# A change to a kernel

A Trainium2 kernel in raw Bass. Each change is traced through the code before it is run; then its result is given, and at the end why.

## The inputs

From the reference program:

~~~python
D_MODEL = 1024
BATCH = 1
SEQ = 256
DEPTH = 2
GROUP_WIDTH = D_MODEL // 4
HEAD_DIM = 64
N_FOX_HEADS = GROUP_WIDTH // HEAD_DIM
N_DIL_HEADS = GROUP_WIDTH // HEAD_DIM
N_DIFF_HEADS = GROUP_WIDTH // HEAD_DIM
DIFF_HALF = HEAD_DIM // 2
S5_CH = 16
S5_GROUPS = GROUP_WIDTH // S5_CH
S5_STATE = 64
BLOCK = 128
DIL_PAIRS = ((128, 1), (512, 4), (2048, 16))
REL_BUCKETS = 32
REL_MAX_EXACT = REL_BUCKETS // 2
REL_MAX_DIST = 2048
N_KEYS = 128
N_EXPERTS = N_KEYS * N_KEYS
PEER_HEADS = 8
PEER_TOPK = 16
PEER_QDIM = 256
PEER_CHUNK = 128
RMS_EPS = 1e-6
SPLIT_SIZES = [GROUP_WIDTH, GROUP_WIDTH, GROUP_WIDTH, N_FOX_HEADS,
               GROUP_WIDTH, GROUP_WIDTH, GROUP_WIDTH,
               GROUP_WIDTH, GROUP_WIDTH, GROUP_WIDTH,
               GROUP_WIDTH]
SPLIT_POINTS = [int(v) for v in np.cumsum(SPLIT_SIZES)[:-1]]
IN_WIDTH = int(sum(SPLIT_SIZES))
kernel_name = "hybrid_fox_dilated_diff_s5_peer"
~~~

The reference program's inputs, by name, type and shape:

~~~text
x: float32 [1, 256, 1024]
w_in: float32 [2, 1024, 2564]
b_forget: float32 [2, 4]
w_out: float32 [2, 1024, 1024]
norm_mix: float32 [2, 1024]
norm_ffn: float32 [2, 1024]
fox_q_norm: float32 [2, 64]
fox_k_norm: float32 [2, 64]
dil_q_norm: float32 [2, 64]
dil_k_norm: float32 [2, 64]
diff_q_norm: float32 [2, 32]
diff_k_norm: float32 [2, 32]
diff_lambda: float32 [2, 4, 32]
diff_out_norm: float32 [2, 64]
rel_bias: float32 [32, 8]
s5_a_re: float32 [2, 16, 64]
s5_a_im: float32 [2, 16, 64]
s5_log_dt: float32 [2, 16]
s5_b_re: float32 [2, 16, 64, 16]
s5_b_im: float32 [2, 16, 64, 16]
s5_c_re: float32 [2, 16, 16, 64]
s5_c_im: float32 [2, 16, 16, 64]
s5_d: float32 [2, 16, 16]
s5_glu_w: float32 [2, 256, 256]
s5_glu_b: float32 [2, 256]
peer_wq: float32 [2, 1024, 2048]
peer_keys: float32 [2, 8, 2, 128, 128]
peer_u: float32 [2, 16384, 1024]
peer_v: float32 [2, 16384, 1024]
~~~

## The kernel

This version passes the check below. Parts that the changes do not touch are left out, as marked.

~~~python
import math
from contextlib import ExitStack
import numpy as np
import concourse.bass as bass
from concourse import mybir
ALU = mybir.AluOpType
ACT = mybir.ActivationFunctionType
AX = mybir.AxisListType.X
F32 = mybir.dt.float32
U32 = mybir.dt.uint32
P = 128
D = 1024
SEQ = 256
NB = SEQ // P
DEPTH = 2
KC = D // P
GW = D // 4
HD = 64
NH = GW // HD
DH = HD // 2
S5_G, S5_C, S5_N = 16, 16, 64
NJ = S5_G * S5_N // P
BUCKETS, MAX_EXACT, MAX_DIST = 32, 16, 2048
NK = 128
NE = NK * NK
PH, TOPK = 8, 16
HP = 2 * PH
SLOTS = PH * TOPK
EPS = 1e-6
NEG = -1.0e30
RING_G = 4
RING = 2 * RING_G
# ... lines 33 to 45 stand in the diff
KEY_GROUPS = (2, 0, 1)
KEYS_DONE = (5, 8, 11)
OUT_CUTS = (0, 3, 6, KC)
# ... lines 49 to 51 left out
R_BF = 384
R_LAM = 388
# ... lines 54 to 56 left out
R_W = 1032
# ... lines 58 to 61 left out
C_GAIN = 662
# ... lines 63 to 66 left out
S_CI = S_CR + GW
S_W = S_CI + GW
# ... lines 69 to 81 left out
        self.eng, self.sem, self.n = eng, sem, 0
# ... lines 83 to 86 left out
    def free(self, ins):
        ins.then_inc(self.sem, 1)
        self.n += 1
    def join(self):
        self.eng.wait_ge(self.sem, self.n)
def plan_steps():
    project = [[f"project {k}", f"project {k + 1}"] for k in range(0, KC, 2)]
    start = [["rows 0", "square 0"], ["mean 0"] + project[0], project[1], project[2], ["row"] + project[3] + ["z"]]
    middle = [["s5 in", "lam", "qk sums"],
              ["bu", "qk scale 0"],
              ["keys 0", "turn back 0"],
              ["logits 0", "softmax 0", "turn back 1"],
              ["logits 2", "differ 0", "scan 0"],
              ["weights 0", "keys 1", "softmax 1", "scan 1"],
# ... lines 101 to 119 left out
    def do(names, n):
        for name in names:
            word = name.rsplit(" ", 1)
            if word[-1].isdigit():
# ... lines 124 to 132 stand in the diff
             ["project 0", "project 1", "project 2", "pairs 1", "ids 1"],
             ["project 3", "project 4", "project 5", "pairs 2", "ids 2"],
             ["row", "project 6", "project 7", "pairs 3", "ids 3", "z"]]
# ... lines 136 to 158 left out
def trunk(nc, x_in, w_in, w_out, row_in, gain_ffn, s5_in, glu_w, peer_wq, keys_t, table_u, table_v,
          rel_bias, const_in, bucket_in, out):
    ctx = ExitStack()
    with ctx:
        def sb(name, shape, dt=F32):
            return ctx.enter_context(nc.sbuf_tensor(name, shape, dt))
        def sem(name):
            return ctx.enter_context(nc.semaphore(name))
        ring_u = sb("ring_u", [P, RING, D])
        ring_v = sb("ring_v", [P, RING, D])
        W = sb("W", [P, 16384])
        x = sb("x", [P, NB, D])
        h = sb("h", [P, NB, D])
        hT = sb("hT", [P, KC, P])
        zq = sb("zq", [P, ZQ_W])
        zkv = sb("zkv", [P, NB, KV_W])
        bias = sb("bias", [P, 2 * NH, SEQ])
        cst = sb("cst", [P, C_W])
        row = sb("row", [P, R_W])
        s5t = sb("s5t", [P, 3072])
        glu = sb("glu", [P, 2, GW])
        small = sb("small", [P, 768])
        mags = sb("mags", [P, DEPTH, NJ])
        ids = sb("ids", [P, NB, SLOTS], U32)
# ... lines 183 to 185 left out
        weights = sb("weights", [P, RING])
        diag = sb("diag", [P, RING, P])
        junk = sb("junk", [P, D], mybir.dt.bfloat16)
        win = W[:, WIN_AT:WIN_AT + WIN_SLOTS * IN_W].rearrange("p (k n) -> p k n", n=IN_W)
        wout_v = W[:, 8192:16384].rearrange("p (k n) -> p k n", k=KC)
        wq_slots = [W[:, 8192 + 4096 * i:12288 + 4096 * i].rearrange("p (k n) -> p k n", k=KC) for i in range(2)]
# ... lines 192 to 197 stand in the diff
        ones, causal = cst[:, C_ONE:C_ONE + P], cst[:, C_MASK:C_MASK + P]
        hm2, hm4 = cst[:, C_HM2:C_HM2 + 2], cst[:, C_HM4:C_HM4 + 4]
        mixed = h
        def by(ap, n):
            return ap.rearrange("p (n k) -> p n k", k=n)
        cosT, sinT = by(s5t[:, 0:1024], P), by(s5t[:, 1024:2048], P)
        bT = by(s5t[:, 2048:2560], P)
        cR, cI = s5t[:, 2560:2816], s5t[:, 2816:3072]
        pbuf = by(T[:, 0:1024], SEQ)
        um = by(T[:, 0:1024], P)
        pT = by(T[:, 1024:2048], P)
        qm = T[:, 2048:3072]
# ... lines 210 to 216 stand in the diff
        posf, idf = T[:, 640:768], [T[:, 768:896], T[:, 896:1024]]
        i16, pos = by(T[:, 1024:1280].bitcast(U32), TOPK), by(T[:, 1280:1408].bitcast(U32), TOPK)
        posd = T[:, 1408:1536].bitcast(U32)
        cand = by(T[:, 1536:2048], 2 * P)
        hit = T[:, 2048:2560].rearrange("p (n k a) -> p n k a", k=TOPK, a=TOPK)
        kts, qts, sc2 = by(T[:, 2560:4608], NK), by(T[:, 4608:6656], P), by(T[:, 6656:7168], NK)
        mix_rstd, ffn_rstd = small[:, 8:9], [small[:, 408 + b:409 + b] for b in range(NB)]
        def gain_cols(n, i):
            c0 = C_GAIN + (2 * (n // NB) + i) * KC
# ... lines 226 to 232 stand in the diff
        s5_in_done = [sem(f"s5_in_{n}") for n in range(DEPTH)]
        lines_ps, lines_copied = sem("lines_ps"), sem("lines_copied")
        s5_tabled, s5_out, out_stored = sem("s5_tabled"), sem("s5_out"), sem("out_stored")
        u_in = [sem(f"u_in{i}") for i in range(RING)]
        v_in = [sem(f"v_in{i}") for i in range(RING)]
        dots_done, gelu_done, weights_done, diag_ready, v_used = (
            sem("dots_done"), sem("gelu_done"), sem("weights_done"), sem("diag_ready"), sem("v_used"))
# ... lines 240 to 246 stand in the diff
        sumsq, mean_inv, rstd, h_ready = sem("sumsq"), sem("mean_inv"), sem("rstd"), sem("h_ready")
        rows_ps, rows_dve, rows_act = sem("rows_ps"), sem("rows_dve"), sem("rows_act")
        chunk_used, z_ps, z_dve, z_act = sem("chunk_used"), sem("z_ps"), sem("z_dve"), sem("z_act")
        s5_exp, s5_ang, s5_sin, s5_bx, s5_bt_ps = sem("s5_exp"), sem("s5_ang"), sem("s5_sin"), sem("s5_bx"), sem("s5_bt_ps")
        lam_sum, lam_exp = sem("lam_sum"), sem("lam_exp")
        qk_inv, qk_rstd, qk_ready = sem("qk_inv"), sem("qk_rstd"), sem("qk_ready")
        f_bias, f_ln, f_ready = sem("f_bias"), sem("f_ln"), sem("f_ready")
        keys_ps, keys_ready = sem("keys_ps"), sem("keys_ready")
        logit_ps, logit_max, p_exp, p_ready = sem("logit_ps"), sem("logit_max"), sem("p_exp"), sem("p_ready")
        pT_ps, pT_ready, o_ps, o_used = sem("pT_ps"), sem("pT_ready"), sem("o_ps"), sem("o_used")
        co_inv, co_rstd, co_ready = sem("co_inv"), sem("co_rstd"), sem("co_ready")
        uT_ps, um_ready, bu_ps, bu_used = sem("uT_ps"), sem("um_ready"), sem("bu_ps"), sem("bu_used")
        s5_state, y_ps, y_ready, g_ready = sem("s5_state"), sem("y_ps"), sem("y_ready"), sem("g_ready")
        gT_ps, gT_ready, glu_ps, glu_sum, glu_sig, mixed_ready = (
            sem("gT_ps"), sem("gT_ready"), sem("glu_ps"), sem("glu_sum"), sem("glu_sig"), sem("mixed_ready"))
        gain_ps, mT_ps, mT_dve, mT_act, wo_ps, x_ready = sem("gain_ps"), sem("mT_ps"), sem("mT_dve"), sem("mT_act"), sem("wo_ps"), sem("x_ready")
        qT_ps, qT_ready, sc_ps, sc_used = sem("qT_ps"), sem("qT_ready"), sem("sc_ps"), sem("sc_used")
        best_sub, gate_exp, ids_ready, gates_ready = sem("best_sub"), sem("gate_exp"), sem("ids_ready"), sem("gates_ready")
        K_BANK, Q_BANK = (2, 6, 6), (3, 5, 7)
        def o_at(g):
            return ps[:, 3, 0:256] if g == 1 else ps[:, 7, 256:512]
        plan = plan_steps()
        def walk(steps):
# ... lines 270 to 289 stand in the diff
            for n in range(PASSES):
                layer, b = n // NB, n % NB
# ... lines 292 to 340 stand in the diff
                        continue
                    if n and i >= 2:
# ... lines 343 to 348 stand in the diff
            sp.wait_ge(out_stored, 16 * NB)
        @block.scalar
        def _(a):
            step = Order(a, act_step)
            def phases(_, n):
                a.wait_ge(s5_in_done[n], 16)
                a.activation(small[:, 16:24], s5p[n][:, S_DT:S_DT + NJ], ACT.Exp).then_inc(s5_exp, 1)
                a.wait_ge(s5_ang, 2 * n + 1)
                a.activation(mags[:, n, :], small[:, 24:32], ACT.Exp).then_inc(s5_exp, 1)
            def lines_out(n, i):
                a.wait_ge(lines_ps, 1)
                a.activation(line_sb, ps[0:2 * NH, 0, :], ACT.Copy).then_inc(lines_copied, 1)
# ... lines 361 to 375 stand in the diff
                    a.wait_ge(sumsq, m)
                    a.wait_ge(mean_inv, m)
                a.activation(junk[:, :], x[:, b, :], ACT.Square, accum_out=small[:, 0:1]).then_inc(sumsq, 1)
            def mean(n, i):
                m = 2 * n + i
                a.wait_ge(mean_inv, m + 1)
                a.activation((mix_rstd, ffn_rstd[n % NB])[i], small[:, 4:5], ACT.Sqrt).then_inc(rstd, 1)
            def rows(n, i):
# ... lines 384 to 386 left out
                for k in range(4, KC):
                    a.activation(hT[:, k, :], ps[:, 3 + 2 * i, (k - 4) * P:(k - 3) * P], ACT.Copy,
                                 scale=gain_cols(n, i)[:, k:k + 1]).then_inc(rows_act, 1)
            def layer_row(n, i):
                if n % NB == 0:
                    a.wait_ge(lam_sum, n // NB + 1)
                    a.activation(small[:, 42:44], small[:, 40:42], ACT.Exp).then_inc(lam_exp, 1)
# ... lines 394 to 403 stand in the diff
                    a.wait_ge(ids_ready, 4 * n)
                u2 = T[:, 0:1024].rearrange("p (h j t) -> p h j t", h=2, j=4)
                for j in range(4):
                    a.activation(u2[:, :, j, :], by(ps[:, 2, 0:256], P), ACT.Copy, scale=hm4[:, j:j + 1]).then_inc(um_ready, 1)
            def keys(n, g):
# ... lines 409 to 415 left out
                for j in range(c):
                    a.activation(q4[:, :, j, :], tq, ACT.Copy, scale=hm[:, j:j + 1]).then_inc(keys_ready, 1)
# ... lines 418 to 429 stand in the diff
                a.wait_ge(logit_max, 4 * n + g + 1)
                if 4 * n + g:
# ... lines 432 to 473 left out
            def take_dots(n, i):
# ... lines 475 to 480 left out
                a.activation(acts[:, g * RING_G:(g + 1) * RING_G], dots[:, g * RING_G:(g + 1) * RING_G],
                             ACT.Gelu_apprx_tanh, scale=ffn_rstd[n % NB]).then_inc(gelu_done, 1)
            def weigh(n, i):
# ... lines 484 to 487 left out
                for s in range(g * RING_G, (g + 1) * RING_G):
                    a.activation(diag[:, s, :], ident, ACT.Copy, scale=weights[:, s:s + 1]).then_inc(diag_ready, 1)
            walk({"phases": phases, "lines": lines_out, "tables": tables, "square": square, "mean": mean, "rows": rows,
                  "row": layer_row, "z": z_out, "s5 in": s5_inputs, "keys": keys, "qk sums": qk_sums, "softmax": softmax,
                  "weights": head_weights, "co sums": co_sums, "s5 out": s5_output, "gate rows": gate_rows, "glu": glu_out,
                  "mixed rows": mixed_rows, "query": query, "ids": find_ids, "dots": take_dots, "weigh": weigh})
        @block.vector
# ... lines 495 to 501 stand in the diff
                for part in (PI_A, PI_B, PI_C):
# ... lines 503 to 516 stand in the diff
                at = tables_at[n]
                cosT, sinT, cR, cI = by(at[:, 0:1024], P), by(at[:, 1024:2048], P), at[:, 2560:2816], at[:, 2816:3072]
                v.wait_ge(s5_sin, 2 * n + 2)
                step(v.tensor_tensor(cosT, cosT, cosT, ALU.mult))
# ... lines 521 to 548 left out
                step(v.tensor_tensor(b2, b0, b1, ALU.add))
                step(v.tensor_scalar(bx[:, 1, :, 0, :], b2, hm2[:, 0:1], None, ALU.mult))
                v.tensor_scalar(bx[:, 1, :, 1, :], b2, hm2[:, 1:2], None, ALU.mult).then_inc(s5_bx, 1)
                step(v.tensor_copy(cR, s5p[n][:, S_CR:S_CR + GW]))
# ... lines 553 to 559 stand in the diff
                if m:
                    v.wait_ge(rstd, m)
                step(v.tensor_scalar(small[:, 4:5], small[:, 0:1], 1.0 / D, EPS, ALU.mult, ALU.add))
                v.reciprocal(small[:, 4:5], small[:, 4:5]).then_inc(mean_inv, 1)
            def rows(n, i):
                v.wait_ge(rows_ps, 2 * n + i + 1)
                v.tensor_tensor(hT[:, 0:4, :], by(ps[:, 2 + 2 * i, :], P), bc(gain_cols(n, i)[:, 0:4], 2, P), ALU.mult)\
                    .then_inc(rows_dve, 1)
            def gain(n, i):
# ... lines 569 to 573 left out
            def layer_row(n, i):
# ... lines 575 to 577 left out
                lam = row[:, R_LAM:R_LAM + 128].rearrange("p (a b d) -> p a b d", a=2, b=2)
                prod = small[:, 224:288].rearrange("p (a d) -> p a d", a=2)
                step(v.tensor_tensor(prod, lam[:, :, 0, :], lam[:, :, 1, :], ALU.mult))
                v.reduce_sum(small[:, 40:42], prod, AX).then_inc(lam_sum, 1)
# ... lines 582 to 585 left out
            def lam_out(n, i):
# ... lines 587 to 589 left out
                step(v.tensor_tensor(nlam, small[:, 43:44], small[:, 42:43], ALU.subtract))
                step(v.tensor_tensor(nlam, nlam, row[:, R_LC:R_LC + 1], ALU.subtract))
            nlam = small[:, 44:45]
# ... lines 593 to 630 stand in the diff
                    for a_, src in enumerate((zq[:, GW * g:GW * (g + 1)], zkv[:, b, KEYS + GW * g:KEYS + GW * (g + 1)])):
                        zz = by(src, w)
                        r = rs[:, a_, NH * g:NH * g + heads]
# ... lines 634 to 637 left out
                    for zz, gg in pair:
                        v.tensor_tensor(zz, zz, bc(gg, 1, heads), ALU.mult).then_inc(qk_ready, 1)
# ... lines 640 to 832 left out
        def _(pe):
            pe.wait_ge(cst_in, 16)
            pe.wait_ge(x_load, 16)
            def rows(n, i):
# ... lines 837 to 839 left out
                    pe.wait_ge(mT_act, 2 * n + 2)
                elif n:
                    pe.wait_ge(sc_used, 4 * n - 2)
# ... lines 843 to 848 stand in the diff
                if i:
                    pe.wait_ge(ffn_load, 16 * (n + 1))
                    for c in range(2):
                        mm = pe.matmul(ps[:, 2 + c, :], ones[0:1, :], gain_f[:, c * 512:(c + 1) * 512], start=True, stop=True)
# ... lines 853 to 874 stand in the diff
                    if k == KC - 1:
                        mm.then_inc(z_ps, 1)
# ... lines 877 to 884 stand in the diff
            def bu(n, i):
                pe.wait_ge(um_ready, 4 * n + 4)
                if n < NB:
                    pe.wait_ge(s5_tabled, 1)
                else:
                    pe.wait_ge(s5_load, 16 * (n // NB))
                for hf in range(2):
                    for r in range(2):
                        for j in range(4):
                            mm = pe.matmul(ps[:, 4 + 2 * hf + r, j * P:(j + 1) * P], bT[:, 2 * r + hf, :], um[:, 4 * hf + j, :],
                                           start=True, stop=True)
                mm.then_inc(bu_ps, 1)
            def keys(n, k):
# ... lines 898 to 906 left out
                for i in range(2):
                    for s in range(b + 1):
                        c0 = KEYS + GW * g + i * P
# ... lines 910 to 1005 left out
            def mixed_rows(n, i):
# ... lines 1007 to 1013 left out
                for k in range(6 * i, 6 + 2 * i):
                    mm = pe.transpose(ps[:, 4 + k // 4, (k % 4) * P:(k % 4 + 1) * P], mixed[:, n % NB, k * P:(k + 1) * P], ident)
                mm.then_inc(mT_ps, 1)
            def out_rows(n, i):
                if i == 0:
                    pe.wait_ge(mT_dve, n + 1)
                    pe.wait_ge(wout_load, 16 * (n + 1))
                    pe.wait_ge(p_exp, 16 * n + 16)
                pe.wait_ge(mT_act, 2 * n + 1 + i // 2)
                for k in range(OUT_CUTS[i], OUT_CUTS[i + 1]):
                    for c in range(2):
                        mm = pe.matmul(ps[:, 2 + c, :], hT[:, k, :], wout_v[:, k, c * 512:(c + 1) * 512], start=(k == 0), stop=(k == KC - 1))
                if i == 2:
                    mm.then_inc(wo_ps, 1)
            def query(n, q):
                if q == 0:
                    pe.wait_ge(rows_dve, 2 * n + 2)
# ... lines 1031 to 1037 stand in the diff
                                       start=(k == 0), stop=(k == KC - 1))
                mm.then_inc(qT_ps, 1)
            def score(n, q):
# ... lines 1041 to 1043 left out
                pe.wait_ge(qT_ready, 4 * n + q + 1)
                for i in range(4):
                    mm = pe.matmul(ps[:, 2 + q, i * NK:(i + 1) * NK], qts[:, 4 * q + i, :], kts[:, 4 * q + i, :], start=True, stop=True)
                mm.then_inc(sc_ps, 1)
            def add_rows(n, i):
                m, g = HALVES * n + i, i % 2
                if i == 0:
                    if n:
                        pe.wait_ge(x_done, n)
                    else:
                        pe.wait_ge(s5_tabled, DEPTH)
                for j in range(RING_G):
                    s, k = g * RING_G + j, RING_G * i + j
                    pe.wait_ge(v_in[s], 16 * (m // 2 + 1))
                    pe.wait_ge(diag_ready, RING_G * m + j + 1)
                    for c in range(2):
# ... lines 1060 to 1066 stand in the diff
        def _(gp):
            gp.wait_ge(toep_out, 16)
            gp.wait_ge(s5_out, 16 * (DEPTH - 1))
# ... lines 1070 to 1123 left out
        lam = 0.8 - 0.6 * math.exp(-0.3 * n)
        c[n] = lam, 1.0 - lam, n * NE, 0.0
    return c
def kernel(x, w_in, b_forget, w_out, norm_mix, norm_ffn, fox_q_norm, fox_k_norm, dil_q_norm, dil_k_norm,
# ... lines 1128 to 1131 left out
    L = DEPTH
    rows = np.concatenate([np.asarray(t).reshape(L, -1) for t in (
        fox_q_norm, fox_k_norm, dil_q_norm, dil_k_norm, diff_q_norm, diff_k_norm, diff_out_norm, b_forget,
        diff_lambda, layer_constants(), s5_d, s5_glu_b)], axis=1)
# ... lines 1136 to 1147 left out
    w_in = np.concatenate([parts[i] for i in IN_ORDER], axis=2)
    dt = np.repeat(np.asarray(s5_log_dt)[:, :, None], S5_N, axis=2)
    s5 = np.concatenate([by_state(s5_a_re), by_state(s5_a_im), by_state(dt), by_state(s5_b_re), by_state(s5_b_im),
                         c_blocks(s5_c_re), c_blocks(s5_c_im)], axis=2)
    keys = np.asarray(peer_keys).reshape(L, HP, NK, P).transpose(0, 3, 1, 2)
# ... lines 1153 to 1165 left out
~~~

## The check

Each version is built for the chip and then run in the instruction-level simulator with its race detector on. The run must end, and the outputs must be finite and agree with the reference within bounds. A version can fail by a data race, a semaphore race, a deadlock, NaN or inf, wrong values, a read of memory that it has not written, or a refusal by the build. The simulator fills memory that was never written with NaN and refuses most reads of bytes that still belong to an earlier tile.

## Change 1, to the kernel above

~~~diff
--- before.py
+++ after.py
@@ -33,13 +33,15 @@
 PASSES = DEPTH * NB
 HALVES = SLOTS // RING_G
 IN_SPLIT = [GW, GW, GW, NH, GW, GW, GW, GW, GW, GW, GW]
-IN_ORDER = [0, 4, 7, 10, 3, 1, 5, 8, 2, 6, 9]
+IN_ORDER = [7, 10, 8, 9, 1, 2, 0, 3, 5, 6, 4]
 IN_W = sum(IN_SPLIT)
 SU, FF = 3 * GW, 4 * GW
 ZQ_W = FF + NH
 KV_W = IN_W - ZQ_W
 KEYS, VALS = 0, 3 * GW
-BANK_CUTS = [0, 512, 1024, 1412, 1796, 2180, IN_W]
+BANK_CUTS = [0, 512, 1024, 1536, 1796, 2308, IN_W]
+FIRST_CUTS = (0, 1024, 1796, IN_W)
+TOEP_W = 384
 WIN_SLOTS = 5
 WIN_AT = 2560
 GROUPS = (2, 2, 0, 1)
@@ -124,9 +126,19 @@
                 plan.append((word[0], n, int(word[1])))
             else:
                 plan.append((name, n, 0))
-    first = [["lines"], ["rows 0", "square 0", "phases 0", "tables 0", "phases 1", "mean 0", "tables 1"]] + project + \
-        [["row", "z", "turned 0", "turned 1"]] + middle + \
-        [["score 0", "best 0", "pairs 0", "query 1", "score 1", "ids 0", "query 2", "score 2", "query 3", "score 3"]]
+    first = [["lines", "rows 0", "square 0", "mean 0", "phases 0", "tables 0"],
+             ["columns 0", "columns 1", "columns 2", "columns 3", "z 0", "row"],
+             ["columns 4", "s5 in", "lam", "qk sums 1", "columns 5", "turned 0", "bu", "qk scale 2"],
+             ["keys 0", "turn back 0", "columns 6", "logits 0", "softmax 0", "turn back 1"],
+             ["columns 7", "z 1", "logits 2", "differ 0", "scan 0"],
+             ["weights 0", "columns 8", "softmax 1", "scan 1", "qk sums 2"],
+             ["heads 0", "columns 9", "differ 1", "qk scale 3", "turn on 0"],
+             ["weights 1", "keys 1", "columns 10", "logits 4", "columns 11", "logits 5", "softmax 2", "z 2", "qk sums 3", "turn on 1"],
+             ["weights 2", "heads 1", "inverse 2", "qk scale 1"],
+             ["keys 2", "heads 2", "logits 6", "co sums"]] + middle[10:14] + \
+        [["out 0", "gated", "phases 1"], ["mixed rows 1", "out 1", "out 2", "rows 1", "square 1", "gain"],
+         ["query 0", "tables 1", "turned 1", "mean 1"],
+         ["score 0", "best 0", "pairs 0", "query 1", "score 1", "ids 0", "query 2", "score 2", "query 3", "score 3"]]
     for names in first:
         do(names, 0)
     inner = [["best 1"], ["rows 0", "square 0", "best 2"], ["mean 0", "best 3"],
@@ -192,6 +204,9 @@
         wq_early = [ring_u[:, 4 * i:4 * i + 4, :].rearrange("p a d -> p (a d)").rearrange("p (k n) -> p k n", k=KC) for i in range(2)]
         def wq_at(n, i):
             return wq_early[i] if n == 0 and i < 2 else wq_slots[i % 2]
+        first_at = [t.rearrange("p (k n) -> p k n", k=KC) for t in (
+            W[:, 8192:16384], ring_u[:, :, :].rearrange("p a d -> p (a d)")[:, 0:KC * (FIRST_CUTS[2] - FIRST_CUTS[1])],
+            ring_v[:, :, :].rearrange("p a d -> p (a d)")[:, 0:KC * (FIRST_CUTS[3] - FIRST_CUTS[2])])]
         T = W[:, 0:8192]
         ident, tri = cst[:, C_ID:C_ID + P], cst[:, C_TRI:C_TRI + P]
         triones = cst[:, C_TRI:C_TRI + 2 * P]
@@ -210,7 +225,8 @@
         kT = T[:, 3072:3584].rearrange("p (i k) -> p i k", k=SEQ)
         ybuf, sbuf, gT = T[:, 3584:3840], T[:, 3840:4096], T[:, 1024:1280]
         s5a, s5b, s5c, s5d = [by(T[:, 4096 + 1024 * i:5120 + 1024 * i], P) for i in range(4)]
-        sq = T[:, 4096:5632]
+        sq = T[:, 4096:5632].rearrange("p (a n) -> p a n", a=2)
+        sq_first = ring_v[:, 6, 0:512].rearrange("p (a n) -> p a n", a=2)
         gain_f = T[0:1, 7168:8192]
         co_sq, skip = T[:, 7168:7424], T[:, 7424:7680]
         v16, i16f, best = by(T[:, 0:256], TOPK), by(T[:, 256:512], TOPK), by(T[:, 512:640], TOPK)
@@ -226,7 +242,7 @@
             return cst[:, c0:c0 + KC]
         ps = ctx.enter_context(nc.psum_tensor("ps", [P, 8, 512], F32))
         lines = nc.dram_tensor("lines", [2 * NH, 512], F32, kind="Internal").ap()
-        toep = nc.dram_tensor("toep", [2 * NH, P, 512], F32, kind="Internal").ap()
+        toep = nc.dram_tensor("toep", [2 * NH, P, TOEP_W], F32, kind="Internal").ap()
         s5_dram = nc.dram_tensor("s5_dram", [DEPTH - 1, P, 3072], F32, kind="Internal").ap()
         cst_in, x_load, line_in = sem("cst_in"), sem("x_load"), sem("line_in")
         bias_in, lines_out, toep_out = sem("bias_in"), sem("lines_out"), sem("toep_out")
@@ -240,7 +256,9 @@
         x_done = sem("x_done")
         dve_step, act_step = sem("dve_step"), sem("act_step")
         win_in = [sem(f"win_in{k}") for k in range(WIN_SLOTS)]
+        first_in = [sem(f"first_in{k}") for k in range(KC)]
         wq_in = [sem(f"wq_in{k}") for k in range(2)]
+        wq_early_in = [sem(f"wq_early_in{k}") for k in range(2)]
         row_load, s5_load, glu_load, ffn_load, wout_load, keys_load = (
             sem("row_load"), sem("s5_load"), sem("glu_load"), sem("ffn_load"), sem("wout_load"),
             sem("keys_load"))
@@ -270,20 +288,53 @@
             for name, n, i in plan:
                 if name in steps:
                     steps[name](n, i)
-        line = ring_u[0:BUCKETS + 2, 0, 0:512]
-        tab = ring_u[0:BUCKETS + 2, 2, 0:2 * NH]
-        line_sb = ring_u[0:2 * NH, 3, 0:512]
-        s5p = [ring_v[:, 0, 0:S_W], ring_v[:, 7, 0:S_W]]
-        ang, turns = by(ring_v[:, 1, :], P), by(ring_v[:, 2, :], P)
-        bsc = [ring_v[:, 3, :], h[:, 1, :]]
-        tables_at = [s5t[:, :], ring_v[:, 4:7, :].rearrange("p a n -> p (a n)")]
+        line = ring_u[0:BUCKETS + 2, 7, 0:512]
+        line_sb = ring_u[0:2 * NH, 7, 512:1024]
+        tab = ring_u[0:BUCKETS + 2, 6, 512:512 + 2 * NH]
+        s5p = [T[:, 7168:7168 + S_W], ring_v[:, 7, 0:S_W]]
+        angs = [by(T[:, 1024:2048], P), by(ring_v[:, 0, :], P)]
+        turn_counts = [by(T[:, 2048:3072], P), by(ring_v[:, 1, :], P)]
+        bsc = [T[:, 6144:7168], ring_v[:, 2, :]]
+        tables_at = [s5t[:, :], ring_v[:, 3:6, :].rearrange("p a n -> p (a n)")]
+        def z_bank(n, bank):
+            return (2, 3, 0, 1, 0, 1)[bank] if n == 0 else 2 + bank
+        def z_counts(n, group):
+            return (3 * n + 3, 4 * n + 4) if group is None else (3 * n + (1, 3, 3)[group], 4 * n + (1, 2, 4)[group])
+        QK_HEADS = ((0, 16), (8, 16), (0, 4), (4, 8))
+        def qk_count(n, i):
+            return n + 3 if i == 0 else i
         block = ctx.enter_context(nc.Block())
         @block.sync
         def _(sp):
+            x_rows = x_in.rearrange("(b p) d -> p b d", p=P)
             sp.dma_start(line, bucket_in).then_inc(line_in, 16)
             sp.dma_start(tab, rel_bias).then_inc(line_in, 16)
+            sp.dma_start(x[:, 0, :], x_rows[:, 0, :]).then_inc(x_load, 16)
             sp.dma_start(cst[:, :], const_in).then_inc(cst_in, 16)
-            sp.dma_start(x[:, :, :], x_in.rearrange("(b p) d -> p b d", p=P)).then_inc(x_load, 16)
+            sp.dma_start(s5p[0], s5_in[0]).then_inc(s5_in_done[0], 16)
+            def load_columns(group, rows, k):
+                c0, c1 = FIRST_CUTS[group:group + 2]
+                src = w_in[0, :, c0:c1].rearrange("(k p) n -> p k n", p=P)
+                sp.dma_start(first_at[group][:, rows, :], src[:, rows, :]).then_inc(first_in[k], 16)
+            for k in range(4):
+                load_columns(0, slice(2 * k, 2 * k + 2), k)
+            sp.dma_start(row[:, :], row_in[0].partition_broadcast(P)).then_inc(row_load, 16)
+            sp.wait_ge(lines_copied, 1)
+            sp.dma_start(lines, line_sb).then_inc(lines_out, 16)
+            sp.wait_ge(lines_out, 16)
+            spread = bass.AP(lines.tensor, 0, [[512, 2 * NH], [0, P], [1, TOEP_W]])
+            sp.dma_start(toep, spread).then_inc(toep_out, 16)
+            for k in range(2):
+                load_columns(1, slice(4 * k, 4 * k + 4), 4 + k)
+            sp.wait_ge(toep_out, 16)
+            for i in range(2 * NH):
+                skew = bass.AP(toep.tensor, i * P * TOEP_W + P - 1, [[TOEP_W - 1, P], [1, SEQ]])
+                sp.dma_start(bias[:, i, :], skew).then_inc(bias_in, 16)
+            for k in range(2):
+                load_columns(2, slice(4 * k, 4 * k + 4), 6 + k)
+            sp.dma_start(s5p[1], s5_in[1]).then_inc(s5_in_done[1], 16)
+            sp.dma_start(glu[:, :, :], glu_w[0].rearrange("(k p) n -> p k n", p=P)).then_inc(glu_load, 16)
+            sp.dma_start(x[:, 1, :], x_rows[:, 1, :]).then_inc(x_load, 16)
             def load_chunk(n, k):
                 slot = (k + 2) % WIN_SLOTS
                 sp.dma_start(win[:, slot, :], w_in[n // NB, k * P:(k + 1) * P, :]).then_inc(win_in[slot], 16)
@@ -292,49 +343,32 @@
                 if n:
                     sp.wait_ge(qT_ps, 4 * n)
                     sp.wait_ge(h_ready, n)
-                for k in range(3):
-                    load_chunk(n, k)
-                    if n == 0 and k < DEPTH:
-                        sp.dma_start(s5p[k], s5_in[k]).then_inc(s5_in_done[k], 16)
-                if n:
+                    for k in range(3):
+                        load_chunk(n, k)
                     sp.wait_ge(sc_used, 4 * n)
-                for k in range(3, WIN_SLOTS):
-                    load_chunk(n, k)
-                if b == 0:
-                    if layer:
+                    for k in range(3, WIN_SLOTS):
+                        load_chunk(n, k)
+                    if b == 0:
                         sp.wait_ge(mixed_ready, n)
-                    sp.dma_start(row[:, :], row_in[layer].partition_broadcast(P)).then_inc(row_load, 16)
-                    if layer:
+                        sp.dma_start(row[:, :], row_in[layer].partition_broadcast(P)).then_inc(row_load, 16)
                         sp.wait_ge(s5_out, 16 * layer)
                         sp.wait_ge(y_ps, n)
                         sp.dma_start(s5t[:, :], s5_dram[layer - 1]).then_inc(s5_load, 16)
-                    sp.dma_start(glu[:, :, :], glu_w[layer].rearrange("(k p) n -> p k n", p=P)).then_inc(glu_load, 16)
+                        sp.dma_start(glu[:, :, :], glu_w[layer].rearrange("(k p) n -> p k n", p=P)).then_inc(glu_load, 16)
+                    for k in range(WIN_SLOTS, KC):
+                        sp.wait_ge(chunk_used, (KC - 1) * (n - 1) + k - WIN_SLOTS + 1)
+                        load_chunk(n, k)
+                sp.wait_ge(z_ps, 6 * n + 6 if n else 2)
+                sp.dma_start(wout_v, w_out[layer].rearrange("(k p) n -> p k n", p=P)).then_inc(wout_load, 16)
                 if n == 0:
-                    sp.wait_ge(lines_copied, 1)
-                    sp.dma_start(lines, line_sb).then_inc(lines_out, 16)
-                    sp.wait_ge(lines_out, 16)
-                    spread = bass.AP(lines.tensor, 0, [[512, 2 * NH], [0, P], [1, 512]])
-                    sp.dma_start(toep, spread).then_inc(toep_out, 16)
-                for k in range(WIN_SLOTS, KC):
-                    sp.wait_ge(chunk_used, (KC - 1) * n + k - WIN_SLOTS + 1)
-                    load_chunk(n, k)
-                if n == 0:
-                    sp.wait_ge(toep_out, 16)
-                    for i in range(2 * NH):
-                        skew = bass.AP(toep.tensor, i * P * 512 + P - 1, [[511, P], [1, SEQ]])
-                        sp.dma_start(bias[:, i, :], skew).then_inc(bias_in, 16)
+                    sp.wait_ge(z_ps, 4)
                     for i in range(2):
                         sp.dma_start(wq_at(n, i), peer_wq[layer, :, i * 512:(i + 1) * 512].rearrange("(k p) n -> p k n", p=P))\
-                            .then_inc(wq_in[i], 16)
-                sp.wait_ge(z_ps, 6 * n + 6)
-                sp.dma_start(wout_v, w_out[layer].rearrange("(k p) n -> p k n", p=P)).then_inc(wout_load, 16)
+                            .then_inc(wq_early_in[i], 16)
                 sp.wait_ge(y_ready, n + 1)
                 sp.dma_start(gain_f, gain_ffn[layer:layer + 1, :]).then_inc(ffn_load, 16)
                 sp.wait_ge(mixed_ready, n + 1)
                 sp.dma_start(kts, keys_t[layer]).then_inc(keys_load, 16)
-                if n == 0:
-                    sp.wait_ge(s5_tabled, 2)
-                    sp.dma_start(s5_dram[0], tables_at[1]).then_inc(s5_out, 16)
                 sp.wait_ge(wo_ps, n + 1)
                 for i in range(4):
                     if n == 0 and i < 2:
@@ -343,6 +377,9 @@
                         sp.wait_ge(qT_ps, 4 * n + i - 1)
                     sp.dma_start(wq_at(n, i), peer_wq[layer, :, i * 512:(i + 1) * 512].rearrange("(k p) n -> p k n", p=P))\
                         .then_inc(wq_in[i % 2], 16)
+                if n == 0:
+                    sp.wait_ge(s5_tabled, 2)
+                    sp.dma_start(s5_dram[0], tables_at[1]).then_inc(s5_out, 16)
             for b in range(NB):
                 sp.wait_ge(x_done, PASSES - NB + b + 1)
                 sp.dma_start(out[b * P:(b + 1) * P, :], x[:, b, :]).then_inc(out_stored, 16)
@@ -361,15 +398,15 @@
             def tables(_, n):
                 sinT, cosT = by(tables_at[n][:, 1024:2048], P), by(tables_at[n][:, 0:1024], P)
                 a.wait_ge(s5_ang, 2 * n + 2)
-                a.activation(sinT, ang, ACT.Sin).then_inc(s5_sin, 1)
-                a.activation(cosT, ang, ACT.Sin, scale=0.5).then_inc(s5_sin, 1)
+                a.activation(sinT, angs[n], ACT.Sin).then_inc(s5_sin, 1)
+                a.activation(cosT, angs[n], ACT.Sin, scale=0.5).then_inc(s5_sin, 1)
             def square(n, i):
                 m, b = 2 * n + i, n % NB
                 if i == 0:
                     if n >= NB:
                         a.wait_ge(x_done, n - NB + 1)
-                    elif n == 0:
-                        a.wait_ge(x_load, 16)
+                    else:
+                        a.wait_ge(x_load, 16 * (n + 1))
                 else:
                     a.wait_ge(x_ready, n + 1)
                 if m:
@@ -394,10 +431,13 @@
             def z_out(n, i):
                 b = n % NB
                 a.wait_ge(rstd, 2 * n + 1)
-                for bank, dst in ((1, zq[:, 512:1024]), (3, zkv[:, b, 384:768]), (4, zkv[:, b, 768:1152]), (5, zkv[:, b, 1152:1536])):
+                kv = zkv[:, b, :].rearrange("p (s k) -> p s k", s=2)
+                for bank, dst in ((1, kv[:, :, 512:768]), (2, kv[:, :, 0:256]), (4, kv[:, :, 256:512]), (5, zq[:, 256:512])):
+                    if n == 0 and bank // 2 != i:
+                        continue
                     a.wait_ge(z_ps, 6 * n + bank + 1)
-                    c0, c1 = BANK_CUTS[bank:bank + 2]
-                    a.activation(dst, ps[:, 2 + bank, 0:c1 - c0], ACT.Copy, scale=mix_rstd).then_inc(z_act, 1)
+                    src = ps[:, z_bank(n, bank), 0:BANK_CUTS[bank + 1] - BANK_CUTS[bank]]
+                    a.activation(dst, src if bank == 5 else by(src, 256), ACT.Copy, scale=mix_rstd).then_inc(z_act, 1)
             def s5_inputs(n, i):
                 a.wait_ge(uT_ps, n + 1)
                 if n:
@@ -418,12 +458,15 @@
                 a.activation(kT[:, :, 0:nk], ps[:, K_BANK[g], 0:2 * nk].rearrange("p (i k) -> p i k", k=nk), ACT.Copy)\
                     .then_inc(keys_ready, 1)
             def qk_sums(n, i):
-                a.wait_ge(f_bias, n + 1)
-                step(a.activation(small[:, 56:60], small[:, 48:52], ACT.Abs))
-                step(a.activation(small[:, 56:60], small[:, 56:60], ACT.Exp, scale=-1.0))
-                a.activation(small[:, 64:68], small[:, 56:60], ACT.Ln, bias=1.0).then_inc(f_ln, 1)
-                a.wait_ge(qk_inv, n + 1)
-                a.activation(small[:, 128:160], small[:, 96:128], ACT.Sqrt).then_inc(qk_rstd, 1)
+                if i in (0, 2):
+                    a.wait_ge(f_bias, n + 1)
+                    step(a.activation(small[:, 56:60], small[:, 48:52], ACT.Abs))
+                    step(a.activation(small[:, 56:60], small[:, 56:60], ACT.Exp, scale=-1.0))
+                    a.activation(small[:, 64:68], small[:, 56:60], ACT.Ln, bias=1.0).then_inc(f_ln, 1)
+                a.wait_ge(qk_inv, qk_count(n, i))
+                h0, h1 = QK_HEADS[i]
+                inv, rs = [small[:, c:c + 32].rearrange("p (a n) -> p a n", a=2)[:, :, h0:h1] for c in (96, 128)]
+                a.activation(rs, inv, ACT.Sqrt).then_inc(qk_rstd, 1)
             def softmax(n, g):
                 nk = P * (n % NB + 1)
                 lg = ps[:, 2:4, :].rearrange("p c n -> p (c n)")
@@ -495,7 +538,6 @@
         def _(v):
             step = Order(v, dve_step)
             v.wait_ge(cst_in, 16)
-            v.wait_ge(x_load, 16)
             def reduce_angle(t, k):
                 step(v.tensor_scalar(k, t, 1.0 / TWO_PI, ROUND, ALU.mult, ALU.add))
                 step(v.tensor_scalar(k, k, ROUND, None, ALU.subtract))
@@ -503,14 +545,14 @@
                     step(v.scalar_tensor_tensor(out=t, in0=k, scalar=-part, in1=t, op0=ALU.mult, op1=ALU.add))
             def phases(_, n):
                 ar, ai = s5p[n][:, S_AR:S_AR + NJ], s5p[n][:, S_AI:S_AI + NJ]
-                th, kk = small[:, 208:216], small[:, 216:224]
+                th, kk, ang = small[:, 208:216], small[:, 216:224], angs[n]
                 v.wait_ge(s5_in_done[n], 16)
                 v.wait_ge(s5_exp, 2 * n + 1)
                 v.tensor_tensor(small[:, 24:32], small[:, 16:24], ar, ALU.mult).then_inc(s5_ang, 1)
                 step(v.tensor_tensor(th, small[:, 16:24], ai, ALU.mult))
                 reduce_angle(th, kk)
                 step(v.tensor_tensor(ang, bc(th, 2, P), bc(cst[:, C_TAU:C_TAU + P], 1, NJ), ALU.mult))
-                reduce_angle(ang, turns)
+                reduce_angle(ang, turn_counts[n])
                 v.tensor_scalar(ang, ang, 3.1415925, -3.1415925, ALU.min, ALU.max).then_inc(s5_ang, 1)
             def tables(_, n):
                 ar, ai, mag = s5p[n][:, S_AR:S_AR + NJ], s5p[n][:, S_AI:S_AI + NJ], mags[:, n, :]
@@ -553,7 +595,7 @@
                 step(v.tensor_scalar(cI, s5p[n][:, S_CI:S_CI + GW], -1.0, None, ALU.mult))
             def turned(_, n):
                 v.wait_ge(s5_bt_ps, n + 1)
-                v.tensor_copy(tables_at[n][:, 2048:2560], ps[:, 1 - n, :]).then_inc(s5_tabled, 1)
+                v.tensor_copy(tables_at[n][:, 2048:2560], ps[:, 4 - 4 * n, :]).then_inc(s5_tabled, 1)
             def mean(n, i):
                 m = 2 * n + i
                 v.wait_ge(sumsq, m + 1)
@@ -593,38 +635,45 @@
             def z_out(n, i):
                 b = n % NB
                 v.wait_ge(rstd, 2 * n + 1)
-                v.wait_ge(z_ps, 6 * n + 1)
-                v.tensor_scalar(zq[:, 0:512], ps[:, 2, :], mix_rstd, None, ALU.mult).then_inc(z_dve, 1)
-                v.wait_ge(z_ps, 6 * n + 3)
-                v.tensor_scalar(zq[:, FF:ZQ_W], ps[:, 4, 0:NH], mix_rstd, None, ALU.mult).then_inc(z_dve, 1)
-                v.tensor_scalar(zkv[:, b, 0:384], ps[:, 4, NH:388], mix_rstd, None, ALU.mult).then_inc(z_dve, 1)
+                for bank, c0, c1, dst in ((0, 0, 512, zq[:, 512:1024]), (3, 0, GW, zq[:, 0:GW]), (3, GW, GW + NH, zq[:, FF:ZQ_W])):
+                    if n == 0 and bank // 2 != i:
+                        continue
+                    v.wait_ge(z_ps, 6 * n + bank + 1)
+                    v.tensor_scalar(dst, ps[:, z_bank(n, bank), c0:c1], mix_rstd, None, ALU.mult).then_inc(z_dve, 1)
             def qk_sums(n, i):
                 b = n % NB
                 f = small[:, 48:52]
-                v.wait_ge(z_dve, 3 * n + 3)
-                v.wait_ge(z_act, 4 * n + 4)
-                v.tensor_tensor(f, zq[:, FF:FF + NH], row[:, R_BF:R_BF + NH], ALU.add).then_inc(f_bias, 1)
-                step(v.tensor_tensor(sq[:, 0:768], zq[:, 0:768], zq[:, 0:768], ALU.mult))
-                step(v.tensor_tensor(sq[:, 768:1536], zkv[:, b, KEYS:KEYS + 768], zkv[:, b, KEYS:KEYS + 768], ALU.mult))
-                s2 = sq.rearrange("p (a n) -> p a n", a=2)
+                done = z_counts(n, (None, 0, 1, 2)[i])
+                v.wait_ge(z_dve, done[0])
+                v.wait_ge(z_act, done[1])
+                if i in (0, 2):
+                    v.tensor_tensor(f, zq[:, FF:FF + NH], row[:, R_BF:R_BF + NH], ALU.add).then_inc(f_bias, 1)
+                c0, c1 = ((0, 768), (512, 768), (0, 256), (256, 512))[i]
+                s2 = sq_first if i else sq
+                step.free(v.tensor_tensor(s2[:, 0, 0:c1 - c0], zq[:, c0:c1], zq[:, c0:c1], ALU.mult))
+                step(v.tensor_tensor(s2[:, 1, 0:c1 - c0], zkv[:, b, KEYS + c0:KEYS + c1], zkv[:, b, KEYS + c0:KEYS + c1], ALU.mult))
                 st = small[:, 96:128].rearrange("p (a n) -> p a n", a=2)
-                step(v.reduce_sum(st[:, :, 0:8], s2[:, :, 0:512].rearrange("p a (n d) -> p a n d", d=HD), AX))
-                step(v.reduce_sum(st[:, :, 8:16], s2[:, :, 512:768].rearrange("p a (n d) -> p a n d", d=DH), AX))
-                step(v.tensor_scalar(st[:, :, 0:8], st[:, :, 0:8], 1.0 / HD, EPS, ALU.mult, ALU.add))
-                step(v.tensor_scalar(st[:, :, 8:16], st[:, :, 8:16], 1.0 / DH, EPS, ALU.mult, ALU.add))
-                v.reciprocal(small[:, 96:128], small[:, 96:128]).then_inc(qk_inv, 1)
+                h0, h1 = QK_HEADS[i]
+                if h0 < 8:
+                    k1 = min(h1, 8)
+                    step(v.reduce_sum(st[:, :, h0:k1], s2[:, :, 0:HD * (k1 - h0)].rearrange("p a (n d) -> p a n d", d=HD), AX))
+                    step(v.tensor_scalar(st[:, :, h0:k1], st[:, :, h0:k1], 1.0 / HD, EPS, ALU.mult, ALU.add))
+                if h1 > 8:
+                    step(v.reduce_sum(st[:, :, 8:16], s2[:, :, c1 - c0 - GW:c1 - c0].rearrange("p a (n d) -> p a n d", d=DH), AX))
+                    step(v.tensor_scalar(st[:, :, 8:16], st[:, :, 8:16], 1.0 / DH, EPS, ALU.mult, ALU.add))
+                v.reciprocal(st[:, :, h0:h1], st[:, :, h0:h1]).then_inc(qk_inv, 1)
             def qk_scale(n, i):
                 b, f = n % NB, small[:, 48:52]
-                if i == 0:
+                if i in (0, 3):
                     v.wait_ge(f_ln, n + 1)
                     ls, nls = small[:, 352 + NH * b:356 + NH * b], small[:, 360 + NH * b:364 + NH * b]
                     step(v.tensor_scalar(nls, f, 0.0, None, ALU.min))
                     step(v.tensor_tensor(ls, nls, small[:, 64:68], ALU.subtract))
                     v.tensor_scalar(nls, ls, -1.0, None, ALU.mult).then_inc(f_ready, 1)
-                    v.wait_ge(qk_rstd, n + 1)
+                v.wait_ge(qk_rstd, n + 3 if n else (0, 3, 1, 2)[i])
                 width, gains = (HD, HD, DH), (R_FQ, R_DQ, R_CQ)
                 rs = small[:, 128:160].rearrange("p (a n) -> p a n", a=2)
-                for k, g in (((0, 2), (1, 0)), ((2, 1),))[i]:
+                for k, g in (((0, 2), (1, 0)), ((2, 1),), ((0, 2),), ((1, 0),))[i]:
                     w, r0 = width[g], gains[g]
                     heads = GW // w
                     pair = []
@@ -843,6 +892,8 @@
                     pe.wait_ge(h_ready, n)
                     if n >= NB:
                         pe.wait_ge(x_done, n - NB + 1)
+                    else:
+                        pe.wait_ge(x_load, 32)
                 for k in range(KC):
                     mm = pe.transpose(ps[:, 2 + 2 * i + k // 4, (k % 4) * P:(k % 4 + 1) * P], x[:, b, k * P:(k + 1) * P], ident)
                 mm.then_inc(rows_ps, 1)
@@ -853,22 +904,44 @@
                     mm.then_inc(gain_ps, 1)
             def turned(_, n):
                 pe.wait_ge(s5_bx, n + 1)
-                pe.wait_ge(lines_copied, 1)
+                if n:
+                    pe.wait_ge(z_act, 4)
                 for k in range(4):
-                    mm = pe.transpose(ps[:, 1 - n, k * P:(k + 1) * P], bsc[n][:, 512 + k * P:512 + (k + 1) * P], ident)
+                    mm = pe.transpose(ps[:, 4 - 4 * n, k * P:(k + 1) * P], bsc[n][:, 512 + k * P:512 + (k + 1) * P], ident)
                 mm.then_inc(s5_bt_ps, 1)
             def lines_out(n, i):
                 pe.wait_ge(line_in, 32)
                 pe.matmul(ps[0:2 * NH, 0, :], tab, line, start=True, stop=True).then_inc(lines_ps, 1)
+            def first_columns(n, i):
+                group, part = i // 4, i % 4
+                if i == 0:
+                    pe.wait_ge(rows_dve, 1)
+                    pe.wait_ge(rows_act, 4)
+                elif i == 4:
+                    pe.wait_ge(lines_copied, 1)
+                elif i == 8:
+                    pe.wait_ge(z_dve, 3)
+                    pe.wait_ge(z_act, 2)
+                if group == 0:
+                    pe.wait_ge(first_in[part], 16)
+                elif part % 2 == 0:
+                    pe.wait_ge(first_in[2 + 2 * group + part // 2], 16)
+                for k in range(2 * part, 2 * part + 2):
+                    for bank in range(2 * group, 2 * group + 2):
+                        c0, c1 = BANK_CUTS[bank:bank + 2]
+                        a0 = c0 - FIRST_CUTS[group]
+                        mm = pe.matmul(ps[:, z_bank(0, bank), 0:c1 - c0], hT[:, k, :], first_at[group][:, k, a0:a0 + c1 - c0],
+                                       start=(k == 0), stop=(k == KC - 1))
+                        if k == KC - 1:
+                            mm.then_inc(z_ps, 1)
             def project(n, k):
                 if k == 0:
                     pe.wait_ge(rows_dve, 2 * n + 1)
                     pe.wait_ge(rows_act, 4 * (2 * n + 1))
-                    if n:
-                        pe.wait_ge(qT_ready, 4 * n)
-                        pe.wait_ge(sc_used, 4 * n)
+                    pe.wait_ge(qT_ready, 4 * n)
+                    pe.wait_ge(sc_used, 4 * n)
                 slot = (k + 2) % WIN_SLOTS
-                pe.wait_ge(win_in[slot], 16 * (n * (1 + (slot >= 2)) + k // WIN_SLOTS + 1))
+                pe.wait_ge(win_in[slot], 16 * ((n - 1) * (1 + (slot >= 2)) + k // WIN_SLOTS + 1))
                 for i in range(6):
                     c0, c1 = BANK_CUTS[i:i + 2]
                     mm = pe.matmul(ps[:, 2 + i, 0:c1 - c0], hT[:, k, :], win[:, slot, c0:c1], start=(k == 0), stop=(k == KC - 1))
@@ -877,8 +950,8 @@
                 if k < KC - 1:
                     mm.then_inc(chunk_used, 1)
             def s5_inputs(n, i):
-                pe.wait_ge(z_act, 4 * n + 4)
-                pe.wait_ge(z_dve, 3 * n + 3)
+                pe.wait_ge(z_act, 4 * n + 4 if n else 1)
+                pe.wait_ge(z_dve, 3 * n + 3 if n else 1)
                 for j in range(2):
                     mm = pe.transpose(ps[:, 2, j * P:(j + 1) * P], zq[:, SU + j * P:SU + (j + 1) * P], ident)
                 mm.then_inc(uT_ps, 1)
@@ -1031,7 +1104,10 @@
                     pe.wait_ge(rows_act, 4 * (2 * n + 2))
                 elif q >= 2:
                     pe.wait_ge(qT_ready, 4 * n + q - 1)
-                pe.wait_ge(wq_in[q % 2], 16 * (2 * n + q // 2 + 1))
+                if n == 0 and q < 2:
+                    pe.wait_ge(wq_early_in[q], 16)
+                else:
+                    pe.wait_ge(wq_in[q % 2], 16 * (2 * n + q // 2))
                 for i in range(4):
                     for k in range(KC):
                         mm = pe.matmul(ps[:, 6 + q % 2, i * P:(i + 1) * P], wq_at(n, q)[:, k, i * P:(i + 1) * P], hT[:, k, :],
@@ -1060,7 +1136,8 @@
                         mm = pe.matmul(ps[:, c, :], diag[:, s, :], ring_v[:, s, c * 512:(c + 1) * 512], start=(k == 0),
                                        stop=(k == SLOTS - 1), skip_group_check=True)
                     mm.then_inc(v_used, 1)
-            walk({"lines": lines_out, "turned": turned, "rows": rows, "project": project, "s5 in": s5_inputs, "bu": bu, "keys": keys,
+            walk({"lines": lines_out, "turned": turned, "rows": rows, "project": project,
+                  "columns": first_columns, "s5 in": s5_inputs, "bu": bu, "keys": keys,
                   "logits": logits, "weights": head_weights, "heads": heads, "y": s5_y, "gate rows": gate_rows, "glu": glu_out,
                   "mixed rows": mixed_rows, "out": out_rows, "query": query, "score": score, "rows of v": add_rows})
         @block.gpsimd
~~~

### Trace

1. Hunks in order.
 - Constants: IN_ORDER reordered and BANK_CUTS changed; FIRST_CUTS and TOEP_W=384 added.
 - Plan: `first` rewritten for pass 0, with "columns 0..11", z 0/1/2, split qk sums/scales, and layer 1's tables moved late.
 - Buffers: `first_at` in W[8192:], ring_u, ring_v; `sq_first` in ring_v slot 6; `line`, `tab`, `s5p`, `angs`, `bsc`, `tables_at` moved.
 - DRAM `toep` narrowed. Semaphores `first_in` (8) and `wq_early_in` (2) added.
 - Sync queue: new load order; x in two DMAs on `x_load`; the s5_dram store moved after the wq loads.
 - Scalar/Vector: `tables`, `square`, `z_out`, `qk_sums`, `qk_scale`, `phases`, `turned`; Vector's `x_load` wait dropped.
 - Tensor: `rows`, `turned`, `first_columns`, `project`, `s5_inputs`, `query`.

2. Columns. The splits are fox q,k,v,f; dil q,k,v; diff q,k,v; s5. IN_ORDER gives bank 0 = diff q and s5 u (512), bank 1 = diff k,v (512), bank 2 = fox k,v (1024:1536), bank 3 = fox q and f (260 wide), bank 4 = dil k,v (512), bank 5 = dil q (256). The writes agree: bank 0 to zq[512:1024], with SU=768; bank 3 to zq[0:256] and zq[1024:1028]; bank 5 to zq[256:512]. Banks 1, 2, 4 go through `kv` with s=2, k=768 at 512, 0 and 256, so keys land at 0+c and values at 768+c. KV_W=2564-1028=1536 holds both. `by(src, 256)` is [P,2,256], matching the destination.

3. Do the pass-0 weight buffers overlap other data? Group 0 is 8*1024=8192 words, exactly W[8192:16384]. Group 1 is 8*772=6176 words, ending at ring_u slot 6 word 32; `tab` begins at word 512 of that slot, and `line` and `line_sb` are in slot 7. Group 2 is 8*768=6144, ring_v slots 0–5. `sq_first` is slot 6 and `s5p[1]` slot 7, both disjoint. Layer 1's angle, turn, bsc and table buffers do reuse slots 0–5. Their first writer is Vector in "phases 1", after "qk sums 3", which waits `z_act` 4; that follows Scalar's wait on `z_ps` 6, raised by the last column matmul. The reuse is ordered.

4. PSUM in pass 0: `z_bank` is 2,3,0,1,0,1. columns 0 waits `rows_dve` 1 and `rows_act` 4, freeing banks 2 and 3 from the x transposes. columns 4 waits `lines_copied`, freeing bank 0. columns 8 waits `z_dve` 3 and `z_act` 2: z 0 yields (1,1) and z 1 raises them to (3,2), so banks 0 and 1 are read out. `z_ps` rises 1,2 at part 3, then 3,4, then 5,6, matching `bank + 1`. Can interleaved matmuls spoil the accumulation? By the Trainium skill's PSUM page a first matmul clears written-bits only in its own bank and quadrants. The visible interleaved matmuls use banks 2–7; "turned 0" uses bank 4, and `bu` waits `s5_tabled` 1, after Vector's copy. "turned 1" uses bank 0 after `z_act` 4, and `add_rows` waits `s5_tabled` 2 before using it.

5. Load counts. Group 0 parts use first_in[0..3], rows 2k:2k+2. Group 1 parts 0 and 2 wait first_in[4], [5]; group 2 waits [6], [7], four rows each. All index below KC=8 and each takes one DMA.

6. `x_load` is raised by two DMAs: can a wait for 16 be met by a mixture? The second is issued after `sp.wait_ge(lines_copied, 1)`. That increment needs `lines_ps`, whose matmul follows `pe.wait_ge(x_load, 16)`. So the first has fully landed before the second starts. Square and Tensor rows of n=1 wait 32. Vector's dropped wait is covered by `wo_ps`, which follows Tensor's own x waits.

7. Temporary data in T. `s5p[0]` is T[7168:7960] by the widths (24+256+512=792). `angs[0]`, `turn_counts[0]` and `bsc[0]` take 1024:3072 and 6144:7168. Who overwrites them? `qm` is written in "keys 0" on Scalar, after Scalar passed `s5_ang` 2, which follows Vector's joined angle steps. s5c and s5d hold the scan work on `bu` results; Tensor transposes bsc[0] in "turned 0" before `bu` in its own order, and Vector's s5p reads are joined steps. The lines of turn back are left out, but bu output cannot exist earlier. gain_f arrives after `y_ready` 1.

8. Toeplitz: element (p,j) is at p*384+127-p+j, so the column runs from 0 to 127+255=382, below 384. The step 383 is TOEP_W-1. The copy from 512-word lines takes 384. Correct.

9. qk pieces: i=1,2,3 take heads 8:16, 0:4, 4:8 and columns 512:768, 0:256, 256:512. `qk_inv` goes 1,2,3 in plan order and `qk_count` asks for the same; n=1 asks 4. `qk_rstd` asks 1 for scale 2, 2 for scale 3, 3 for scale 1. Group order 2,0,1 equals KEY_GROUPS, so `qk_ready` keeps its sequence. Does sums 2 overwrite `sq_first` while it is read? Each reduce_sum is a `step`. `step.free` covers one of two disjoint writes; the `step` on the second presumably joins both, since `join` waits for `self.n` (the call method is left out). Scale 2 waits `qk_rstd` 1 before sums 2 writes other heads. `f_bias`, `f_ln` and `f_ready` occur once, in sums 2 and scale 3, before logits 4.

10. Values for heads 3 come from z 2. Tensor's keys 2 needs scale 1, which follows sums 3's wait on `z_act` 4, so they are written first. Tensor's `s5 in` waits (1,1), enough for SU and for bank 2 to be free.

11. Sync queue deadlock? wout waits `z_ps` 2, when group 0 has been read. The early wq loads cover all of ring_u and wait `z_ps` 4; the line matmul preceded that, and `lines_out` was awaited. Query 0 and 1 use `wq_early_in`. wq loads 2 and 3 need only `wo_ps` 1 at n=0 and precede the wait on `s5_tabled` 2, so query 2's wait 16*(0+1) is met. At n=1 queries wait 32,32,48,48, matching the loads. Gpsimd waits `s5_out`, raised after the table store, so ring_v reuse follows the last read.

12. Passes from n=1: slot 2 at k=0 waits 16 and at k=5 waits 32; `chunk_used` begins from (KC-1)*(n-1)=0. At n=2, slot 2 waits 48 and slot 0 waits 32. `row_load`, `glu_load` and `s5_load` keep one increment per layer.

13. Cross-engine order of the late tables: Scalar phases 1 raises `s5_exp` 3, Vector `s5_ang` 3, Scalar mags, Vector `s5_ang` 4, Scalar tables, Vector `s5_bx` 2, Tensor turned 1, Vector copy, then mean 1. No cycle appears. Vector's `tables` scratch and `middle[10:14]` are partly left out; if tables use columns of `small` live in pass 0, that would matter, and it cannot be settled here.

14. No fault remains in the printed lines. The riskiest new access is layer 1's table work on ring_v slots 0–5 beside the group 2 weights, closed by Vector's `v.wait_ge(z_act, done[1])` with the value 4. The forecast is a pass, with residual doubt over the hidden scratch.

Verdict before the run: it passes the check (chance of passing: 80 in 100).

### Result

The version passed the check. It also gave the right result on a Trainium2 chip.

## Why change 1 passed

A near version failed with a semaphore race:

~~~text
SemaphoreRace: PE (I-5962) waits for semaphore $150 wq_in0 >= 16, which can be met by SP (I-85) (incremented it to 16) and also by SP (I-92) (incremented it to 32): on hardware the wait may pass after either.
~~~

From that version to this one (the hunks that bear on the fault; 4 others are left out):

~~~diff
--- before.py
+++ after.py
@@ -258,4 +259,5 @@
         first_in = [sem(f"first_in{k}") for k in range(KC)]
         wq_in = [sem(f"wq_in{k}") for k in range(2)]
+        wq_early_in = [sem(f"wq_early_in{k}") for k in range(2)]
         row_load, s5_load, glu_load, ffn_load, wout_load, keys_load = (
             sem("row_load"), sem("s5_load"), sem("glu_load"), sem("ffn_load"), sem("wout_load"),
@@ -363,5 +365,5 @@
                     for i in range(2):
                         sp.dma_start(wq_at(n, i), peer_wq[layer, :, i * 512:(i + 1) * 512].rearrange("(k p) n -> p k n", p=P))\
-                            .then_inc(wq_in[i], 16)
+                            .then_inc(wq_early_in[i], 16)
                 sp.wait_ge(y_ready, n + 1)
                 sp.dma_start(gain_f, gain_ffn[layer:layer + 1, :]).then_inc(ffn_load, 16)
@@ -1101,5 +1105,8 @@
                 elif q >= 2:
                     pe.wait_ge(qT_ready, 4 * n + q - 1)
-                pe.wait_ge(wq_in[q % 2], 16 * (2 * n + q // 2 + 1))
+                if n == 0 and q < 2:
+                    pe.wait_ge(wq_early_in[q], 16)
+                else:
+                    pe.wait_ge(wq_in[q % 2], 16 * (2 * n + q // 2))
                 for i in range(4):
                     for k in range(KC):
~~~

The change was most easily broken where the first two query-weight loads are issued ahead of the rest. In pass 0 SP issues loads 2 and 3 after `sp.wait_ge(wo_ps, n + 1)`, with no wait for query 0 or 1.

The near version counted early and late loads alike on `wq_in`. PE's wait for 16 could be met by I-85 (to 16) or by I-92 (to 32), and the message names exactly this. Those are, likely, early load 0 and late load 2.

Here the early loads raise `wq_early_in`, once per semaphore, and PE waits with `pe.wait_ge(wq_early_in[q], 16)`. The late ones use `16 * (2 * n + q // 2)`: 16 for q = 2, 3 in pass 0; 32, 32, 48, 48 in pass 1. The load that brings `wq_in[0]` to 32 follows `wo_ps` 2, which PE raises after pass 0's queries; the one to 48 follows `qT_ps` 5, after query 0 of pass 1. So each wait has one increment that can meet it.

The rule comes from the message. The kernel before the change has the near version's shared semaphore and wait formula. The Trainium skill's DMA page also asks for one semaphore per in-flight slot.

The trace in hindsight. The forecast was right. Step 11 came nearest: it notes that wq loads 2 and 3 "need only `wo_ps` 1" and that queries 0 and 1 use `wq_early_in`, but it asks only about deadlock, never whether a later load could meet an earlier wait. Step 6 asks that question properly, for `x_load`.

Step 12 is false in "`row_load`, `glu_load` and `s5_load` keep one increment per layer": layer 0 never raises `s5_load`; layer 1 raises it to 16, which `16 * (n // NB)` asks for there. Step 7's "Vector's s5p reads are joined steps" is not exact either: the read of `ar` in `phases` is no `step` but raises `s5_ang`; the joined `step` that follows it on Vector covers it, so the order it argues for still holds.

Steps 7, 9 and 13 lean on left-out lines: turn back and the scan, the call method of `Order`, and the scratch of `tables`. The pass settles these doubts for the simulator; the stated chip result was also right.

To carry over. When some of a stream's DMAs are issued early and later ones are held behind neither the consumer's first wait nor the completion of the early ones, list every increment that can satisfy that wait; where a later one can, as here, a separate semaphore for the early loads keeps it unambiguous.
